# A change to a kernel

A Trainium2 kernel in raw Bass. Each change is traced through the code before it is run; then its result is given, and at the end why.

## The inputs

From the reference program:

~~~python
D_MODEL = 1024
BATCH = 1
SEQ = 256
DEPTH = 1
RET_HEADS = 4
RET_QK_DIM = 128
RET_V_DIM = 256
RET_CHUNK = 128
RET_QK_W = RET_HEADS * RET_QK_DIM
RET_V_W = RET_HEADS * RET_V_DIM
NA_HEADS = 8
NA_HEAD_DIM = 64
NA_W = NA_HEADS * NA_HEAD_DIM
GRID_W = 64
NA_WIN_ROWS = 8
NA_WIN_COLS = 16
NA_Q_BLOCK_COLS = 16
NA_K_BLOCK_COLS = 32
NA_REL_ROWS = 2 * NA_WIN_ROWS - 1
NA_REL_COLS = 2 * NA_WIN_COLS - 1
D_FF = 2816
RMS_EPS = 1e-6
ROPE_BASE = 10000.0
NEG_INF = -1e30
MIX_SPLITS = (RET_QK_W, RET_QK_W, RET_V_W, RET_V_W, NA_W, NA_W, NA_W, D_MODEL, D_MODEL)
MIX_IN_W = sum(MIX_SPLITS)
DEPTH_2 = 2
N_MIXERS = 2
N_MOBA_LAYERS = (DEPTH_2 + 1) // 2
N_DIFF_LAYERS = DEPTH_2 // 2
MOBA_HEAD_DIM = 64
MOBA_HEADS = D_MODEL // MOBA_HEAD_DIM
MOBA_BLOCK = 256
MOBA_TOPK = 3
MOBA_Q_CHUNK = 16
DIFF_HEAD_DIM = 64
DIFF_HEADS = D_MODEL // (2 * DIFF_HEAD_DIM)
DIFF_Q_BLOCK = 128
D_FF_2 = 4 * D_MODEL
ROPE_THETA = 500000.0
MOBA_ROT = MOBA_HEAD_DIM // 4
LN_EPS = 1e-5
def setup_inputs(seed=0):
    out = dict(first_inputs(seed))
    for name, value in second_inputs(seed + 1).items():
        if name != "x":
            out[name + "_2"] = value
    return out
def setup_inputs(seed=0):
    import zlib
    import numpy as np
    out = dict(_drawn_inputs(seed))
    spreads = {}
    factors = {'na_rel_bias': 8.0,
     'ffn2_post_norm': 3.357,
     'diff_lam_q1_2': 5.783,
     'diff_lam_k1_2': 4.168,
     'diff_lam_k2_2': 3.695,
     'diff_subln_g_2': 8.0}
    for name, (base, spread) in spreads.items():
        noise = np.random.default_rng([zlib.crc32(name.encode()), seed]).standard_normal(out[name].shape)
        drawn = base * np.exp(spread * noise) if base else spread * noise
        out[name] = __import__('jax').numpy.asarray(drawn.astype(out[name].dtype))
    for name, factor in factors.items():
        out[name] = (out[name] * factor).astype(out[name].dtype)
    return out
~~~

## The kernel

This version passes the check below. Parts that the changes do not touch are left out, as marked.

~~~python
from contextlib import ExitStack
from dataclasses import dataclass
from typing import Any
import math
import numpy as np
import concourse.bass as bass
from concourse import mybir
ALU = mybir.AluOpType
ACT = mybir.ActivationFunctionType
AX = mybir.AxisListType
F32 = mybir.dt.float32
F32R = mybir.dt.float32r
U32 = mybir.dt.uint32
I32 = mybir.dt.int32
P = 128
SEQ = 256
NT = SEQ // P
D = 1024
KD = D // P
BANK = 512
D_FF = 2816
FF_B = 256
N_FF = D_FF // FF_B
D_MLP = 4096
MLP_B = 512
N_MLP = D_MLP // MLP_B
UNIT = 2048
RING = 4
AHEAD = 3
RET_H, RET_DK, RET_DV = 4, 128, 256
NA_H, NA_D = 8, 64
GRID = 64
REL_R, REL_C = 15, 31
GRID_R = SEQ // GRID
REL_USED = 2 * GRID_R - 1
ROT = 8
HD = 64
RMS_EPS, LN_EPS, SUBLN_EPS = 1e-6, 1e-5, 1e-5
# ... lines 39 to 45 left out
N_MIX = len(MIX_BLOCKS)
QKV_BLOCKS = [("q", 0), ("k", 0), ("v", 0), ("q", 1), ("k", 1), ("v", 1)]
QKV_COL = {"q": 0, "k": D, "v": 2 * D}
U_FFN1 = 0
U_MIX = U_FFN1 + 3 * N_FF
U_FFN2 = U_MIX + 2 * N_MIX + 2 + 4 + 4
U_MOBA = U_FFN2 + 3 * N_FF
U_MLP1 = U_MOBA + 2 * len(QKV_BLOCKS) + 4
U_DIFF = U_MLP1 + 4 * N_MLP
U_MLP2 = U_DIFF + 2 * len(QKV_BLOCKS) + 4
# ... lines 56 to 61 left out
S_FFN1, S_MIX, S_FFN2, S_MOBA, S_MLP1, S_DIFF, S_MLP2 = range(7)
LAST_UNIT = {S_FFN1: U_MIX - 1, S_MIX: U_FFN2 - 1, S_FFN2: U_MOBA - 1, S_MOBA: U_MLP1 - 1, S_MLP1: U_DIFF - 1,
             S_DIFF: U_MLP2 - 1, S_MLP2: N_UNITS - 1}
CH_START = 0
CH_MIX = 8
CH_NA, CH_RET, CH_MERGED = 16, 20, 28
CH_FFN2, CH_MOBA = 36, 44
CH_MOBA_O, CH_MLP1, CH_DIFF, CH_DIFF_O, CH_MLP2 = 52, 60, 68, 76, 84
# ... lines 70 to 76 stand in the diff
             (None, ["O6", "W7"]), (None, ["O7"]), (None, ["T1"]), (14, []), (15, [])]
N_PIECE = 24
LOOP_STEPS = 4
@dataclass
class Count:
    base: int
    per: int = 0
    turn: Any = None
    def __add__(self, n):
        return Count(self.base + n, self.per, self.turn)
    def value(self, scale=1, plus=0):
        v = self.base * scale + plus
        return v if self.turn is None else self.turn * (self.per * scale) + v
    def slot(self, ring=RING):
        assert self.turn is None or self.per % ring == 0
        return self.base % ring
class Steps:
    def __init__(self, sem):
        self.sem, self.n = sem, 0
    def inc(self, ins):
        ins.then_inc(self.sem, 1)
        self.n += 1
    def wait(self, eng):
        eng.wait_ge(self.sem, self.n)
def two_blocks_kernel(nc, d, out):
    with ExitStack() as ctx:
        def sb(name, shape, dt=F32):
            return ctx.enter_context(nc.sbuf_tensor(name, shape, dt))
        def sem(name):
            return ctx.enter_context(nc.semaphore(name))
# ... lines 107 to 110 left out
        xT_hi = sb("xT_hi", [P, KD, SEQ], F32R)
        xT_lo = sb("xT_lo", [P, KD, SEQ], F32R)
# ... lines 113 to 117 left out
        ident = sb("ident", [P, P])
        ones = sb("ones", [P, P])
        vec_cols = sb("vec_cols", [P, 96])
        adab_cols = sb("adab_cols", [P, 96])
        mod_cols = sb("mod_cols", [P, 96])
        c_act = sb("c_act", [P, KD])
# ... lines 124 to 129 left out
        lam_prod = sb("lam_prod", [P, HD])
        subln = sb("subln", [P, P])
        na_mask = sb("na_mask", [P, GRID])
        sq = sb("sq", [P, NT])
# ... lines 134 to 143 stand in the diff
        bst = sb("bst", [P, NT, 2, 6])
        rel_dram = nc.dram_tensor("rel_scratch", (REL_USED * NA_H, GRID * P), F32, kind="Internal").ap()
        mod_dram = nc.dram_tensor("mod_scratch", (96, P), F32, kind="Internal").ap()
        ps = ctx.enter_context(nc.psum_tensor("ps", [P, 8 * BANK], F32))
        def bank(b, n=1):
            return ps[:, b * BANK:(b + n) * BANK]
        def part(off, n, t=None):
# ... lines 151 to 154 left out
        zt = part(2048, NT * D, NT)
# ... lines 156 to 167 left out
        bias = [part(10240, 512, NT), part(10752, 512, NT)]
# ... lines 169 to 176 left out
        o2 = part(8192, 2048, NT)
# ... lines 178 to 183 left out
        vec_rows, adab_rows = area[0:96, 0:P], area[0:96, P:2 * P]
        rel = area[0:REL_USED * NA_H, 11264 - P:11264]
        mod_rows = piece_acc[0:96, 0, 0:P]
        row_a, row_g, row_b = (aux[:, i * D:(i + 1) * D] for i in range(3))
# ... lines 188 to 193 left out
        w_landed = [sem(f"w_landed{i}") for i in range(RING)]
        w_hi, w_lo, w_used = sem("w_hi"), sem("w_lo"), sem("w_used")
        act_done, hid_done = sem("act_done"), sem("hid_done")
# ... lines 197 to 203 stand in the diff
        xsq_done, rstd_x_done = sem("xsq_done"), sem("rstd_x_done")
        proj_out = sem("proj_out")
        rot_done, headT, headT_out = sem("rot_done"), sem("headT"), sem("headT_out")
        mod_landed = [sem("mod_landed0"), sem("mod_landed1")]
# ... lines 208 to 214 stand in the diff
        exponent_done, decay_done = sem("exponent_done"), sem("decay_done")
        ret_s, ret_p, ret_y, ret_sq, ret_out = (sem("ret_" + n) for n in ("scores", "probs", "sums", "squares", "out"))
        gate_rg, gated, half_merged, merged = sem("gate_rg"), sem("gated"), sem("half_merged"), sem("merged")
        rel_zero, rel_in, rel_out, bias_in, bias_done = (
            sem(n) for n in ("rel_zero", "rel_in", "rel_out", "bias_in", "bias_done"))
        at_s, at_m, at_e, at_w, at_t, at_p, at_sq, at_o, at_out = (
            sem("at_" + n) for n in ("scores", "max", "exp", "weights", "weightsT", "weightsT_out", "squares",
                                     "outputs", "outputs_out"))
        mod_fin, mod_T, mod_row, mod_st = sem("mod_fin"), sem("mod_T"), sem("mod_row"), sem("mod_st")
        x_fin, stored = sem("x_fin"), sem("stored")
        block = ctx.enter_context(nc.Block())
        def chunk_off(s, k):
            if s in (S_FFN1, S_FFN2, S_MLP1):
                return (6, 0)[k // 4] * BANK + (k % 4) * SEQ
            return k * SEQ
        @block.sync
        def _(sp):
            def slot_free(u):
                if u.turn is not None or u.base >= RING:
                    sp.wait_ge(w_lo, u.value(1, 1 - RING))
            def unit(u, src, k):
                slot_free(u)
                dst = w_raw[:, u.slot(), :].rearrange("p (k n) -> p k n", k=k)
                sp.dma_start(dst, src).then_inc(w_landed[u.slot()], 32)
            def swiglu_in(u, w, i, half):
                slot_free(u)
                dst = w_raw[:, u.slot(), :].rearrange("p (k g f) -> p k g f", k=4, g=2)
                for g in range(2):
                    src = w[:, 4 * half:4 * half + 4, g, bass.ds(i.value(FF_B), FF_B)]
                    sp.dma_start(dst[:, :, g, :], src).then_inc(w_landed[u.slot()], 16)
            def swiglu(u0, w_in, w_out):
                w_in = w_in.rearrange("(k p) (g f) -> p k g f", p=P, g=2)
                w_out = w_out.rearrange("(b k p) n -> p b k n", p=P, k=2)
                def out_unit(u, i):
                    slot_free(u)
                    dst = w_raw[:, u.slot(), :].rearrange("p (k n) -> p k n", k=2)
                    src = w_out[:, bass.ds(i.value(), 1), :, :].rearrange("p b k n -> p (b k) n")
                    sp.dma_start(dst, src).then_inc(w_landed[u.slot()], 32)
# ... lines 253 to 264 left out
            def mlp(u0, layer):
# ... lines 266 to 269 left out
                def down(u, i, half):
                    src = w_dn[:, bass.ds(i.value(2, half), 1), :, :].rearrange("p b k n -> p (b k) n")
# ... lines 272 to 287 left out
            def qkv_out(u0, w_in, w_out):
                w_in = w_in.rearrange("(k p) n -> p k n", p=P)
                w_out = w_out.rearrange("(k p) n -> p k n", p=P)
                for b, (name, j) in enumerate(QKV_BLOCKS):
                    for half in range(2):
# ... lines 293 to 298 stand in the diff
                for half in range(2):
                    square(U_MIX + 2 * b + half, w_mix, MIX_COLS[name] // BANK + j, half)
            u = U_MIX + 2 * N_MIX
# ... lines 302 to 316 left out
            for t in range(NT):
                sp.wait_ge(x_fin, t + 1)
                sp.dma_start(out[0, t * P:(t + 1) * P, :], x[:, t, :]).then_inc(stored, 16)
            sp.wait_ge(stored, 16 * NT)
        @block.tensor
        def _(pe):
# ... lines 323 to 341 left out
            def down_unit(u, c0, first, last, tile0=False):
# ... lines 343 to 345 left out
                for t in range(NT):
                    tok = slice(t * P, (t + 1) * P)
                    for n in range(2):
                        col = slice(n * BANK, (n + 1) * BANK)
# ... lines 350 to 355 left out
            def transposes(src, col0, n, off0):
                for c in range(n):
                    for t in range(NT):
                        off = off0 + c * SEQ + t * P
                        mm = pe.transpose(ps[:, off:off + P], src[:, t, col0 + c * P:col0 + (c + 1) * P], ident[:, :])
                return mm
# ... lines 362 to 368 stand in the diff
                        if t == NT - 1:
                            mm.then_inc(chunksT, 1)
            def chunks_of(src, col0, n, off0):
                for c in range(n):
                    transposes(src, col0 + c * P, 1, off0 + c * SEQ).then_inc(chunksT, 1)
# ... lines 374 to 379 left out
            def piece_columns(p, i, col):
                pe.wait_ge(mod_step, p.value(KD, KD))
# ... lines 382 to 388 left out
            def swiglu(u0, b0, p0, ch):
# ... lines 390 to 417 left out
                pe.wait_ge(piece_out, p0 + N_FF + 1)
# ... lines 419 to 442 left out
            def proj(u0, pb, b, half, ch):
                if b >= 2 and half == 0:
                    pe.wait_ge(proj_out, pb + b - 1)
                pair = 4 + 2 * (b % 2)
                in_unit(Count(u0 + 2 * b + half), xT, 4 * half, [pair, pair + 1], half == 0, half == 1,
# ... lines 448 to 454 stand in the diff
            pe.wait_ge(ones_set, 1)
            swiglu(U_FFN1, B_FFN1, 0, CH_START)
# ... lines 457 to 550 left out
            pe.wait_ge(ch_lo, CH_RET + KD)
# ... lines 552 to 569 left out
            pe.transpose(ps[0:96, 4 * BANK:4 * BANK + P], mod_cols[:, :], ident[:, :]).then_inc(mod_T, 1)
            x_chunks(S_FFN2, x)
            pe.wait_ge(mod_row, 1)
            def attention(u0, pb, hb, ab, ch, ch_o, diff):
# ... lines 574 to 627 left out
                for slot, events in ATTENTION:
                    if slot is not None and slot < 12:
                        proj(u0, pb, slot // 2, slot % 2, ch)
                    elif slot is not None:
                        half, n = (slot - 12) // 2, (slot - 12) % 2
                        if slot == 12:
                            pe.wait_ge(proj_out, pb + 6)
                            pe.wait_ge(ch_lo, ch_o + 4)
# ... lines 636 to 647 left out
        def _(act):
            def split_hi(u):
                if u.turn is None and u.base >= N_UNITS:
                    return
                act.wait_ge(w_landed[u.slot()], u_landed(u))
                if u.turn is not None or u.base >= RING:
                    act.wait_ge(w_used, u.value(1, 1 - RING))
                act.activation(hi_w[:, u.slot(), :], w_raw[:, u.slot(), :], ACT.Copy).then_inc(w_hi, 1)
# ... lines 656 to 658 left out
            def chunk_his(first, n, off, dst, dst0, scale=None):
                for k in range(n):
                    act.wait_ge(chunksT, first + (k | 1) + 1)
                    src = ps[:, off(k):off(k) + SEQ]
                    act.activation(dst[:, dst0 + k, :], src, ACT.Copy,
                                   scale=1.0 if scale is None else scale[:, k:k + 1]).then_inc(ch_act, 1)
            def chunk_affine(s, j):
                first = CH_AFTER[s]
                for k in range(KD):
                    act.wait_ge(chunksT, first + (k | 1) + 1)
                    if k >= 2:
                        act.wait_ge(ch_lo, first + k - 1)
# ... lines 671 to 676 stand in the diff
                        act.wait_ge(tile0_done, s + 1)
                    else:
                        act.wait_ge(w_used, LAST_UNIT[s] + 1)
                    act.activation(zt[:, t, :], bank(base + 2 * t, 2), ACT.Square,
                                   accum_out=sq[:, t:t + 1]).then_inc(sq_done, 1)
# ... lines 682 to 688 stand in the diff
                def activation(b, i):
                    act.wait_ge(w_used, unit_of(b, i))
                    if b.turn is not None or i >= 1:
                        act.wait_ge(hid_done, b.value())
                    for t in range(NT):
                        pair = 4 + 2 * (i % 2)
                        ins = act.activation(act_s[:, t, 0:FF_B], ps[:, (pair + t) * BANK:(pair + t) * BANK + FF_B],
                                             ACT.Silu, scale=rstd_x[:, t:t + 1])
                    ins.then_inc(act_done, 1)
# ... lines 698 to 724 left out
            def mlp(u0, b0):
# ... lines 726 to 728 left out
                def activation(b, i):
                    act.wait_ge(w_used, units(b, i, 2 if i == 0 else 0))
                    if b.turn is not None or i >= 1:
                        act.wait_ge(hid_done, b.value())
                    pair = 4 + 2 * (i % 2)
                    act.activation(act_s, bank(pair, 2).rearrange("p (t n) -> p t n", t=NT), ACT.Relu)\
                       .then_inc(act_done, 1)
# ... lines 736 to 754 left out
                for i in range(N_MLP - 3, N_MLP - 1):
                    step(Count(u0 + 2 + 4 * i), Count(b0 + i), i)
                hidden_hi(Count(b0 + N_MLP - 1), N_MLP - 1)
                for half in range(2):
                    split_hi(Count(u0 + 4 * N_MLP - 2 + AHEAD + half))
# ... lines 760 to 775 stand in the diff
            x_squares(S_FFN1, 2)
            def mix_out(b):
                name, j = MIX_BLOCKS[b]
                act.wait_ge(w_used, U_MIX + 2 * b + 2)
# ... lines 780 to 790 left out
                col = slice(j * BANK, (j + 1) * BANK)
                for t in range(NT):
                    dst = {"rq": stage[0][:, t, :], "rk": stage[1][:, t, :], "nq": stage[0][:, t, :],
# ... lines 794 to 798 left out
            for slot in range(2 * N_MIX):
# ... lines 800 to 807 left out
                if 0 <= slot - 11 < RET_H:
# ... lines 809 to 813 left out
                    for t in range(NT):
                        off = (2 + h % 2) * BANK + t * RET_DV
                        ins = act.activation(squares_of[:, t, :], ps[:, off:off + RET_DV], ACT.Square,
                                             accum_out=head_sq[:, h % 2, t:t + 1])
# ... lines 818 to 851 left out
            act.activation(mod_rows[:, :], ps[0:96, 4 * BANK:4 * BANK + P], ACT.Copy).then_inc(mod_row, 1)
            chunk_affine(S_FFN2, 0)
            def attention(u0, pb, hb, ab, ch_o, diff):
                def project_out(b):
# ... lines 856 to 860 left out
                    for t in range(NT):
                        dst = v2[:, t, j * BANK:(j + 1) * BANK] if name == "v" else stage2[n % 2][:, t, :]
                        ins = act.activation(dst, bank(4 + 2 * (b % 2) + t), ACT.Copy)
                    ins.then_inc(proj_out, 1)
                def weights_out(c):
# ... lines 866 to 868 left out
                    act.activation(probsT[:, 0:n], ps[:, 2 * BANK:2 * BANK + n], ACT.Copy).then_inc(at_p, 1)
                def exps(c):
# ... lines 871 to 875 left out
                    for e in range(2):
                        for t in range(NT):
                            pr = probs[:, e * 3 * P:e * 3 * P + P] if t == 0 else probs[:, e * 3 * P + P:(e + 1) * 3 * P]
                            ins = act.activation(pr, pr, ACT.Exp, bias=top[:, e, t:t + 1],
                                                 accum_out=total[:, c % 2, 2 * e + t:2 * e + t + 1])
                    ins.then_inc(at_e, 1)
                def squares(c):
                    act.wait_ge(at_o, ab + c + 1)
                    act.wait_ge(at_sq, c)
                    act.wait_ge(at_out, ab + c)
# ... lines 886 to 895 stand in the diff
                        if event[0] == "W":
                            weights_out(int(event[1:]))
                    for event in before:
                        if event[0] == "S":
                            exps(int(event[1:]))
# ... lines 901 to 918 stand in the diff
        def _(vec):
            steps = Steps(vec_step)
            def then(ins):
                steps.inc(ins)
                steps.wait(vec)
            def split_lo(u):
                if u.turn is None and u.base >= N_UNITS:
                    return
                vec.wait_ge(w_hi, u.value(1, 1))
                vec.tensor_tensor(lo_w[:, u.slot(), :], w_raw[:, u.slot(), :], hi_w[:, u.slot(), :].bitcast(F32),
                                  ALU.subtract).then_inc(w_lo, 1)
            def chunk_los(first, n, off, hi, lo, dst0, scale=None):
                for k in range(n):
                    vec.wait_ge(ch_act, first + (k | 1) + 1)
                    src = ps[:, off(k):off(k) + SEQ]
                    h = hi[:, dst0 + k, :].bitcast(F32)
                    if scale is None:
                        ins = vec.tensor_tensor(lo[:, dst0 + k, :], src, h, ALU.subtract)
                    else:
                        ins = vec.scalar_tensor_tensor(out=lo[:, dst0 + k, :], in0=src, scalar=scale[:, k:k + 1],
                                                       in1=h, op0=ALU.mult, op1=ALU.subtract)
                    ins.then_inc(ch_lo, 1)
# ... lines 941 to 947 left out
            def rsqrt(dst, src, n, scale, eps):
                v, i, y, h = (newton[:, j, 0:n] for j in range(4))
                then(vec.tensor_scalar(v, src, scale, eps, ALU.mult, ALU.add))
                then(vec.tensor_scalar(i.bitcast(U32), v.bitcast(U32), 1, None, ALU.logical_shift_right))
                then(vec.tensor_scalar(y.bitcast(I32), i.bitcast(I32), -1.0, float(0x5F3759DF), ALU.mult, ALU.add))
                for step in range(3):
                    then(vec.tensor_tensor(h, y, y, ALU.mult))
                    then(vec.scalar_tensor_tensor(out=h, in0=h, scalar=-0.5, in1=v, op0=ALU.mult, op1=ALU.mult))
                    then(vec.scalar_tensor_tensor(out=dst if step == 2 else y, in0=h, scalar=1.5, in1=y,
                                                  op0=ALU.add, op1=ALU.mult))
            def x_factor(n):
                vec.wait_ge(xsq_done, NT * n)
                rsqrt(rstd_x[:, :], sq_x[:, :], NT, 1.0 / D, RMS_EPS)
                vec.engine_nop().then_inc(rstd_x_done, 1)
            def rms_update(s, n, base, row, weight):
                vec.wait_ge(sq_done, NT * (n + 1))
                rsqrt(rstd[:, :], sq[:, :], NT, 1.0 / D, RMS_EPS)
                vec.wait_ge(ld_row, 16 * (n + 1))
                for t in range(NT):
# ... lines 967 to 973 stand in the diff
                        vec.wait_ge(tile0_done, s + 1)
                        vec.wait_ge(ld_row, 16 * 3 * (n + 2))
# ... lines 976 to 979 left out
                    z = zt[:, t, :]
                    then(vec.tensor_tensor(z, bank(base + 2 * t, 2), row_a, ALU.mult))
                    then(vec.scalar_tensor_tensor(out=z, in0=x[:, t, :], scalar=ALPHA, in1=z, op0=ALU.mult, op1=ALU.add))
                    for c in range(2):
# ... lines 984 to 997 stand in the diff
                vec.tensor_tensor(hT_lo[:, 0:chunks, :], src.rearrange("p (c n) -> p c n", c=chunks),
                                  hT_hi[:, 0:chunks, :].bitcast(F32), ALU.subtract).then_inc(hidT_lo, 1)
            def piece_half(p, half):
# ... lines 1001 to 1005 left out
                for k in range(4):
# ... lines 1007 to 1010 left out
                    else:
                        vec.wait_ge(mod_step, p.value(KD, c))
# ... lines 1013 to 1015 left out
            def piece_result(p, i, col, more=0):
                vec.wait_ge(piece_cols, p.value(1, 1 + more))
                off = (5 + 2 * (i % 2)) * BANK + col
                vec.tensor_tensor(mod_cols[:, bass.ds(p.value(4), 4)], ps[:, off:off + 4],
                                  adab_cols[:, bass.ds(p.value(4), 4)], ALU.add).then_inc(piece_out, 1)
            def swiglu(u0, b0, p0):
# ... lines 1022 to 1052 left out
                with vec.Fori(0, (N_FF - 3) // LOOP_STEPS) as turn:
                    for j in range(LOOP_STEPS):
# ... lines 1055 to 1061 stand in the diff
                    if b.turn is not None or i >= 1:
                        vec.wait_ge(hidT, b.value())
# ... lines 1064 to 1075 left out
                with vec.Fori(0, (N_MLP - 4) // 2) as turn:
                    for j in range(2):
                        step(Count(u0 + 6 + 4 * j, 8, turn), Count(b0 + 1 + j, 2, turn), 1 + j)
# ... lines 1079 to 1086 stand in the diff
            for i in range(2):
                then(vec.tensor_tensor(lam_prod[:, :], lam_in[:, 2 * i, :], lam_in[:, 2 * i + 1, :], ALU.mult))
                ins = vec.tensor_reduce(lam[:, i:i + 1], lam_prod[:, :], AX.X, ALU.add)
# ... lines 1090 to 1102 stand in the diff
            then(vec.reciprocal(tmp, tmp))
            then(vec.tensor_tensor(s, z, tmp, ALU.mult))
# ... lines 1105 to 1111 left out
            then(vec.tensor_tensor(lam[:, 0:1], lam[:, 3:4], lam[:, 2:3], ALU.subtract))
            then(vec.tensor_scalar(lam[:, 0:1], lam[:, 0:1], -LAMBDA_INIT, None, ALU.add))
            then(vec.tensor_scalar(subln[:, :], subln[:, :], 1.0 - LAMBDA_INIT, None, ALU.mult))
            vec.wait_ge(c_done, 1)
# ... lines 1116 to 1121 stand in the diff
                if 0 <= slot - 15 < NA_H:
                    h = slot - 15
# ... lines 1124 to 1166 left out
                if slot in (5, 6, 10, 11):
# ... lines 1168 to 1171 left out
                    vec.scalar_tensor_tensor(out=decays[h % 2], in0=relu_t[1], scalar=decay[:, RET_H + h:RET_H + h + 1],
                                             in1=decay_tmp, op0=ALU.mult, op1=ALU.add).then_inc(exponent_done, 1)
# ... lines 1174 to 1180 stand in the diff
                                                head_rstd[:, t:t + 1], None, ALU.mult)
                    ins.then_inc(ret_out, 1)
                if slot in (16, 18):
# ... lines 1184 to 1186 left out
                    col = slice(j * BANK, (j + 1) * BANK)
                    vec.tensor_tensor(y_nat[:, :, col], y_nat[:, :, col], silu_rg[j], ALU.mult).then_inc(gated, 1)
                if 0 <= slot - 17 < NA_H:
# ... lines 1190 to 1192 left out
                    src = ps[:, 3 * BANK:3 * BANK + NT * NA_D].rearrange("p (t n) -> p t n", t=NT)
# ... lines 1194 to 1220 left out
            chunk_los(CH_MERGED, 4, lambda k: 6 * BANK + k * SEQ, hT_hi, hT_lo, 0)
            split_lo(Count(u + 5 + AHEAD))
            merge(1)
            split_lo(Count(u + 6 + AHEAD))
# ... lines 1225 to 1233 stand in the diff
            mods = mod_cols[:, :].rearrange("p (l g k) -> p l g k", l=2, g=6)
            for g in (1, 4):
                then(vec.tensor_scalar(mods[:, :, g:g + 2, :], mods[:, :, g:g + 2, :], 1.0, None, ALU.add))
# ... lines 1237 to 1240 left out
            for j in range(1, 4):
                layer, g = (0, 3) if j == 1 else (1, 3 * (j - 2))
                vec.tensor_tensor(aff_a[:, j, :], ln_g[:, j - 1, :], mods[:, layer, g + 1, :], ALU.mult)
                then(vec.tensor_tensor(aff_b[:, j, :], ln_b[:, j - 1, :], mods[:, layer, g + 1, :], ALU.mult))
                ins = vec.tensor_tensor(aff_b[:, j, :], aff_b[:, j, :], mods[:, layer, g, :], ALU.add)
# ... lines 1246 to 1251 stand in the diff
                    vec.wait_ge(proj_out, pb + 3 * (n // 2) + n % 2 + 1)
                    if n == 0:
                        vec.wait_ge(ld_tab, 16 * 5)
# ... lines 1255 to 1264 left out
                    vec.tensor_tensor(b, tm[2], tm[3], ALU.add).then_inc(rot_done, 1)
                def heads_out(n):
# ... lines 1267 to 1269 left out
                    dst = [q2T[0], k2T[0], q2T[1], k2T[1]][n]
                    vec.tensor_copy(dst, bank(0, 2).rearrange("p (c n) -> p c n", c=4)).then_inc(headT_out, 1)
                def scores(c):
# ... lines 1273 to 1276 left out
                    src = bank(0, 2).rearrange("p (e n) -> p e n", e=2)[:, :, 0:3 * P]
                    dst = probs.rearrange("p (e n) -> p e n", e=2)
# ... lines 1279 to 1284 left out
                def combine(c):
# ... lines 1286 to 1293 left out
                    for t in range(NT):
                        second = probs[:, 3 * P:6 * P][:, tiles[t]]
                        ins = vec.scalar_tensor_tensor(out=probs_w[:, tiles[t]], in0=second, scalar=inv[:, 2 + t:3 + t],
                                                       in1=probs_w[:, tiles[t]], op0=ALU.mult, op1=ALU.add)
                    ins.then_inc(at_w, 1)
                def outputs(c):
# ... lines 1300 to 1311 stand in the diff
                            vec.wait_ge(at_p, ab + c + 2)
                        then(vec.reciprocal(inv[:, :], total[:, c % 2, :]))
                        factor = inv[:, :].rearrange("p (e t) -> p e t", e=2).unsqueeze(3).broadcast_to([P, 2, NT, HD])
                        ins = vec.tensor_tensor(
                            o2[:, :, c * P:(c + 1) * P].rearrange("p t (e n) -> p e t n", e=2),
                            ps[:, off:off + 4 * HD].rearrange("p (e t n) -> p e t n", e=2, t=NT), factor, ALU.mult)
                    ins.then_inc(at_out, 1)
# ... lines 1319 to 1324 stand in the diff
                        n = int(event[1:])
                        if event[0] == "O":
# ... lines 1327 to 1352 stand in the diff
        def _(pool):
            pool.memset(ones[:, :], 1.0).then_inc(ones_set, 1)
# ... lines 1355 to 1365 stand in the diff
                const(lam_in[:, i, :], d[name].to_broadcast([P, HD]))
            const(subln[:, :], d["diff_subln_g_2"].to_broadcast([P, P]))
            const(na_mask[:, :], d["na_mask"])
            def row(dst, src):
                pool.dma_start(dst, src.to_broadcast([P, D])).then_inc(ld_row, 16)
            def modulation(layer):
                w = d["ada_w_2"][layer].rearrange("(k p) n -> p k n", p=P)
                p0 = layer * (N_PIECE // 2)
                def piece(p, i):
                    for half in range(2):
                        if p.turn is not None or p.base >= 1:
                            pool.wait_ge(mod_step, p.value(KD, 4 * half + 4 - KD))
                        dst = aux[:, half * UNIT:(half + 1) * UNIT].rearrange("p (k n) -> p k n", k=4)
                        src = w[:, 4 * half:4 * half + 4, bass.ds(i.value(BANK), BANK)]
                        pool.dma_start(dst, src).then_inc(mod_landed[half], 16)
# ... lines 1381 to 1391 left out
            pool.dma_start(rel_dram.rearrange("r (q c) -> r q c", c=P),
                           rel.unsqueeze(1).broadcast_to([REL_USED * NA_H, GRID, P])).then_inc(rel_out, 16)
            pool.wait_ge(rel_out, 16)
            def bias_of(h):
                if h >= 2:
                    pool.wait_ge(at_m, h - 1)
                for r in range(GRID_R):
                    src = bass.AP(tensor=rel_dram.tensor, offset=(h * REL_USED + GRID_R - 1 - r) * GRID * P + GRID - 1,
                                  ap=[[P - 1, GRID], [GRID * P, GRID_R], [1, GRID]])
                    rows = slice((r % 2) * GRID, (r % 2 + 1) * GRID)
                    dst = bias[h % 2][rows, r // 2, :].rearrange("p (k c) -> p k c", c=GRID)
                    pool.dma_start(dst, src).then_inc(bias_in, 16)
# ... lines 1404 to 1407 left out
            pool.wait_ge(mod_step, KD * N_PIECE // 2)
            row(row_a, d["mix_post_norm"])
            for i in range(2):
                pool.dma_start(relu_t[i], d["relu_t"][i]).then_inc(ld_tab, 16)
# ... lines 1412 to 1421 stand in the diff
            pool.dma_start(mod_dram, mod_rows[:, :]).then_inc(mod_st, 16)
            pool.wait_ge(mod_st, 16)
            for n, s in enumerate((S_MOBA, S_MLP1, S_DIFF, S_MLP2)):
                layer, j = n // 2, n % 2
                r0 = 48 * layer + 24 * j + 16
                row(row_a, mod_dram[r0:r0 + KD, :].rearrange("k p -> (k p)").unsqueeze(0))
                row(row_g, d["ln_g_2"][layer, j:j + 1, :])
                row(row_b, d["ln_b_2"][layer, j:j + 1, :])
# ... lines 1430 to 1436 stand in the diff
                    pool.tensor_tensor(x[:, t, :], x[:, t, :], row_b, ALU.add).then_inc(x_new, 1)
                pool.wait_ge(x_new, NT * (n + 1))
# ... lines 1439 to 1472 left out
~~~

## The check

Each version is built for the chip and then run in the instruction-level simulator with its race detector on. The run must end, and the outputs must be finite and agree with the reference within bounds. A version can fail by a data race, a semaphore race, a deadlock, NaN or inf, wrong values, a read of memory that it has not written, or a refusal by the build. The simulator fills memory that was never written with NaN and refuses most reads of bytes that still belong to an earlier tile. The race detector takes semaphore waits and drains, with what follows from them, as order. Queue order serves between TensorE's matmuls and transposes, except in the row-tile case below; on another engine it does not order a compute instruction's write after an earlier compute instruction's read, whatever the distance. It also counts as data races, when nothing orders them, two engines on one PSUM bank and 32-partition quadrant, reads included; two matmuls from different row tiles of one tiling mode into one bank and quadrant; and two Pool instructions in which different Q7 cores both read or both write the same 16 partitions, the cores being counted from each operand's start partition. A wait on an engine's compute instruction covers its earlier compute instructions. Most reads of SBUF or PSUM bytes last written under another tensor's name are refused, padding included.

## Change 1, to the kernel above

~~~diff
--- before.py
+++ after.py
@@ -70,7 +70,8 @@
 CH_AFTER = {-1: CH_START, S_FFN1: CH_MIX, S_MIX: CH_FFN2, S_FFN2: CH_MOBA, S_MOBA: CH_MLP1, S_MLP1: CH_DIFF,
             S_DIFF: CH_MLP2}
 C_F1, C_MIX, C_F2, C_C, C_LNG, C_LNB = 0, 8, 16, 24, 32, 64
-CONST_LOADS = 16 * 15
+VEC_LOADS = 16 * 7
+CONST_LOADS = 16 * 8
 ATTENTION = [(0, []), (1, []), (2, ["H0"]), (3, []), (4, ["H1"]), (5, ["S0"]), (6, ["W0", "S1"]),
              (7, ["O0", "W1", "S2"]), (8, ["O1", "W2", "S3"]), (9, ["O2", "W3", "H2"]), (10, ["O3", "H3"]),
              (11, ["T0", "S4"]), (12, ["W4", "S5"]), (13, ["O4", "W5", "S6"]), (None, ["O5", "W6", "S7"]),
@@ -134,10 +135,11 @@
         rstd = sb("rstd", [P, NT])
         sq_x = sb("sq_x", [P, NT])
         rstd_x = sb("rstd_x", [P, NT])
-        newton = sb("newton", [P, 4, NT])
+        newton = sb("newton", [P, 4, 4 * NT])
         moments = sb("moments", [P, NT, 2])
-        head_sq = sb("head_sq", [P, 2, NT])
-        head_rstd = sb("head_rstd", [P, NT])
+        head_sq = sb("head_sq", [P, 4, NT])
+        head_rstd = sb("head_rstd", [P, 4 * NT])
+        shift = sb("shift", [P, 1])
         top = sb("top", [P, 2, NT])
         total = sb("total", [P, 2, 4])
         inv = sb("inv", [P, 4])
@@ -197,7 +199,8 @@
         hidT, hidT_hi, hidT_lo = sem("hidT"), sem("hidT_hi"), sem("hidT_lo")
         tile0_done = sem("tile0_done")
         sq_done = sem("sq_done")
-        norm_done = sem("norm_done")
+        norm_done = [sem("norm_done0"), sem("norm_done1")]
+        shift_done = sem("shift_done")
         chunksT = sem("chunksT")
         ch_act, ch_lo = sem("ch_act"), sem("ch_lo")
         x_new = sem("x_new")
@@ -208,7 +211,7 @@
         mod_step = sem("mod_step")
         piece_cols, piece_out = sem("piece_cols"), sem("piece_out")
         vec_step, act_step, pool_step = sem("vec_step"), sem("act_step"), sem("pool_step")
-        ld_x, ld_const, ld_row, ld_tab = sem("ld_x"), sem("ld_const"), sem("ld_row"), sem("ld_tab")
+        ld_x, ld_vec, ld_const, ld_row, ld_tab = sem("ld_x"), sem("ld_vec"), sem("ld_const"), sem("ld_row"), sem("ld_tab")
         ones_set = sem("ones_set")
         vecT, vec_out, c_done = sem("vecT"), sem("vec_out"), sem("c_done")
         small_exp, small_in = sem("small_exp"), sem("small_in")
@@ -293,6 +296,7 @@
                         square(u0 + 2 * b + half, w_in, QKV_COL[name] // BANK + j, half)
                 for i in range(4):
                     square(u0 + 2 * len(QKV_BLOCKS) + i, w_out, i % 2, i // 2)
+            sp.wait_ge(ld_x, 16 * NT)
             swiglu(U_FFN1, d["ffn1_w_in"][0], d["ffn1_w_out"][0])
             w_mix = d["w_mix_in"][0].rearrange("(k p) n -> p k n", p=P)
             for b, (name, j) in enumerate(MIX_BLOCKS):
@@ -362,7 +366,7 @@
             def x_chunks(s, src):
                 for t in range(NT):
                     if s >= 0:
-                        pe.wait_ge(norm_done, NT * s + t + 1)
+                        pe.wait_ge(norm_done[t], s + 1)
                     for k in range(KD):
                         off = chunk_off(s, k) + t * P
                         mm = pe.transpose(ps[:, off:off + P], src[:, t, k * P:(k + 1) * P], ident[:, :])
@@ -448,7 +452,7 @@
                         ch if b == 0 else None)
             pe.wait_ge(ld_x, 16 * (NT + 1))
             x_chunks(-1, x)
-            pe.wait_ge(ld_const, CONST_LOADS)
+            pe.wait_ge(ld_vec, VEC_LOADS)
             pe.transpose(ps[:, 6 * BANK:6 * BANK + 96], vec_rows[:, :], ident[0:96, 0:96])
             pe.transpose(ps[:, 7 * BANK:7 * BANK + 96], adab_rows[:, :], ident[0:96, 0:96]).then_inc(vecT, 1)
             pe.wait_ge(vec_out, 1)
@@ -671,6 +675,10 @@
                     off = chunk_off(s, k)
                     act.activation(affine[k % 2], ps[:, off:off + SEQ], ACT.Identity, scale=aff_a[:, j, k:k + 1],
                                    bias=aff_b[:, j, k:k + 1]).then_inc(ch_act, 1)
+            def normalise_tile0(n):
+                act.wait_ge(shift_done, n + 1)
+                act.activation(zt[:, 0, :], zt[:, 0, :], ACT.Identity, scale=rstd[:, 0:1], bias=shift[:, :])\
+                   .then_inc(norm_done[0], 1)
             def out_squares(s, base):
                 for t in range(NT):
                     if t == 0:
@@ -682,7 +690,7 @@
             def x_squares(s, n):
                 for t in range(NT):
                     if s >= 0:
-                        act.wait_ge(norm_done, NT * s + t + 1)
+                        act.wait_ge(norm_done[t], s + 1)
                     act.activation(zt[:, t, :], x[:, t, :], ACT.Square,
                                    accum_out=sq_x[:, t:t + 1]).then_inc(xsq_done, 1)
             def swiglu(u0, b0, n):
@@ -760,16 +768,22 @@
             for t in range(NT):
                 act.dma_start(x[:, t, :], d["x"][0, t * P:(t + 1) * P, :]).then_inc(ld_x, 16)
             act.dma_start(ident[:, :], d["ident"]).then_inc(ld_x, 16)
-            act.wait_ge(ld_x, 16 * (NT + 1))
+            def vector(dst, src):
+                act.dma_start(dst, src).then_inc(ld_vec, 16)
+            for col, name in ((C_F1, "ffn1_pre_norm"), (C_MIX, "mix_pre_norm"), (C_F2, "ffn2_pre_norm"), (C_C, "c_2")):
+                vector(vec_rows[col:col + KD, :], d[name].rearrange("o (k p) -> (o k) p", p=P))
+            vector(vec_rows[C_LNG:C_LNG + 4 * KD, :], d["ln_g_2"].rearrange("l j (k p) -> (l j k) p", p=P))
+            vector(vec_rows[C_LNB:C_LNB + 4 * KD, :], d["ln_b_2"].rearrange("l j (k p) -> (l j k) p", p=P))
+            vector(adab_rows[:, :], d["ada_b_2"].rearrange("l (k p) -> (l k) p", p=P))
+            act.wait_ge(vec_out, 1)
+            chunk_his(CH_START, KD, lambda k: chunk_off(-1, k), xT_hi, 0, vec_cols[:, C_F1:C_F1 + KD])
+            for u in range(AHEAD):
+                split_hi(Count(u))
             x_squares(-1, 1)
+            act.activation(c_act[:, :], vec_cols[:, C_C:C_C + KD], ACT.Silu).then_inc(c_done, 1)
             act.wait_ge(small_in, 2)
             act.activation(dk[:, 1, :], dk[:, 0, :], ACT.Exp, scale=-1.0).then_inc(small_exp, 1)
             act.activation(lam[:, 2:4], lam[:, 0:2], ACT.Exp).then_inc(small_exp, 1)
-            for u in range(AHEAD):
-                split_hi(Count(u))
-            act.wait_ge(vec_out, 1)
-            chunk_his(CH_START, KD, lambda k: chunk_off(-1, k), xT_hi, 0, vec_cols[:, C_F1:C_F1 + KD])
-            act.activation(c_act[:, :], vec_cols[:, C_C:C_C + KD], ACT.Silu).then_inc(c_done, 1)
             swiglu(U_FFN1, B_FFN1, 1)
             out_squares(S_FFN1, 0)
             chunk_his(CH_MIX, KD, lambda k: chunk_off(S_FFN1, k), xT_hi, 0, vec_cols[:, C_MIX:C_MIX + KD])
@@ -886,10 +900,15 @@
                     for t in range(NT):
                         off = 3 * BANK + SEQ + t * P
                         ins = act.activation(squares_of[:, t, 0:P], ps[:, off:off + P], ACT.Square,
-                                             accum_out=head_sq[:, 0, t:t + 1])
+                                             accum_out=head_sq[:, c % 4, t:t + 1])
                     ins.then_inc(at_sq, 1)
                 before = []
                 for slot, events in ATTENTION:
+                    for event in before:
+                        if event[0] == "T":
+                            half = int(event[1:])
+                            base = 4 * BANK if half == 0 else 0
+                            chunk_his(ch_o + 4 * half, 4, lambda k: base + k * SEQ, xT_hi, 4 * half)
                     if slot is not None and 2 <= slot <= 12 and slot % 2 == 0:
                         project_out(slot // 2 - 1)
                     for event in before:
@@ -901,18 +920,17 @@
                     for event in before:
                         if event[0] == "O" and diff:
                             squares(int(event[1:]))
-                        if event[0] == "T":
-                            half = int(event[1:])
-                            base = 4 * BANK if half == 0 else 0
-                            chunk_his(ch_o + 4 * half, 4, lambda k: base + k * SEQ, xT_hi, 4 * half)
                     if slot is not None:
                         split_hi(Count(u0 + slot + AHEAD))
                     before = events
             attention(U_MOBA, PB_MOBA, 4, NA_H, CH_MOBA_O, False)
+            normalise_tile0(0)
             chunk_affine(S_MOBA, 1)
             mlp(U_MLP1, B_MLP1)
+            normalise_tile0(1)
             chunk_affine(S_MLP1, 2)
             attention(U_DIFF, PB_DIFF, 8, NA_H + 8, CH_DIFF_O, True)
+            normalise_tile0(2)
             chunk_affine(S_DIFF, 3)
             mlp(U_MLP2, B_MLP2)
         @block.vector
@@ -967,7 +985,7 @@
                     then(vec.scalar_tensor_tensor(out=zt[:, t, :], in0=bank(base + 2 * t, 2), scalar=rstd[:, t:t + 1],
                                                   in1=row, op0=ALU.mult, op1=ALU.mult))
                     vec.scalar_tensor_tensor(out=x[:, t, :], in0=zt[:, t, :], scalar=weight, in1=x[:, t, :],
-                                             op0=ALU.mult, op1=ALU.add).then_inc(norm_done, 1)
+                                             op0=ALU.mult, op1=ALU.add).then_inc(norm_done[t], 1)
             def layer_norm(s, n, base):
                 for t in range(NT):
                     if t == 0:
@@ -984,14 +1002,19 @@
                         ins = vec.bn_stats(bst[:, t, c, :], zt[:, t, c * BANK:(c + 1) * BANK])
                     then(ins)
                     then(vec.bn_aggr(moments[:, t, :], bst[:, t, :, :].rearrange("p c n -> p (c n)")))
-                    rsqrt(rstd[:, t:t + 1], moments[:, t, 1:2], 1, 1.0, LN_EPS)
-                    ins = vec.tensor_scalar(z, z, moments[:, t, 0:1], rstd[:, t:t + 1], ALU.subtract, ALU.mult)
-                    if s != S_MLP2:
-                        ins.then_inc(norm_done, 1)
-                        continue
-                    then(ins)
-                    then(vec.tensor_tensor(z, z, row_g, ALU.mult))
-                    vec.tensor_tensor(x[:, t, :], z, row_b, ALU.add).then_inc(x_fin, 1)
+                rsqrt(rstd[:, :], moments[:, :, 1], NT, 1.0, LN_EPS)
+                if s != S_MLP2:
+                    vec.scalar_tensor_tensor(out=shift[:, :], in0=moments[:, 0, 0:1], scalar=-1.0, in1=rstd[:, 0:1],
+                                             op0=ALU.mult, op1=ALU.mult).then_inc(shift_done, 1)
+                    vec.tensor_scalar(zt[:, 1, :], zt[:, 1, :], moments[:, 1, 0:1], rstd[:, 1:2], ALU.subtract,
+                                      ALU.mult).then_inc(norm_done[1], 1)
+                    return
+                for t in range(NT):
+                    z = zt[:, t, :]
+                    then(vec.scalar_tensor_tensor(out=z, in0=z, scalar=moments[:, t, 0:1], in1=row_g,
+                                                  op0=ALU.subtract, op1=ALU.mult))
+                    vec.scalar_tensor_tensor(out=x[:, t, :], in0=z, scalar=rstd[:, t:t + 1], in1=row_b,
+                                             op0=ALU.mult, op1=ALU.add).then_inc(x_fin, 1)
             def hidden_lo(b, i, chunks):
                 vec.wait_ge(hidT_hi, b.value(1, 1))
                 src = ps[:, (4 + 2 * (i % 2)) * BANK:(4 + 2 * (i % 2)) * BANK + chunks * SEQ]
@@ -1055,7 +1078,6 @@
                         step(Count(u0 + 8 + 3 * j, 3 * LOOP_STEPS, turn), Count(b0 + 2 + j, LOOP_STEPS, turn), 2 + j)
                 hidden_lo(Count(b0 + N_FF - 1), N_FF - 1, 2)
                 piece_result(Count(p0 + N_FF), 0, 0)
-                split_lo(Count(u0 + 3 * N_FF - 1 + AHEAD))
             def mlp(u0, b0):
                 def product(b, i):
                     vec.wait_ge(act_done, b.value(1, 1))
@@ -1079,8 +1101,14 @@
                 for i in range(N_MLP - 3, N_MLP - 1):
                     step(Count(u0 + 2 + 4 * i), Count(b0 + i), i)
                 hidden_lo(Count(b0 + N_MLP - 1), N_MLP - 1, 4)
-                for half in range(2):
-                    split_lo(Count(u0 + 4 * N_MLP - 2 + AHEAD + half))
+                split_lo(Count(u0 + 4 * N_MLP - 2 + AHEAD))
+            vec.wait_ge(vecT, 1)
+            then(vec.tensor_copy(vec_cols[:, :], ps[:, 6 * BANK:6 * BANK + 96]))
+            vec.tensor_copy(adab_cols[:, :], ps[:, 7 * BANK:7 * BANK + 96]).then_inc(vec_out, 1)
+            chunk_los(CH_START, KD, lambda k: chunk_off(-1, k), xT_hi, xT_lo, 0, vec_cols[:, C_F1:C_F1 + KD])
+            for u in range(AHEAD):
+                split_lo(Count(u))
+            x_factor(1)
             vec.wait_ge(ld_const, CONST_LOADS)
             then(vec.tensor_scalar(dk[:, 5, :], decay[:, :], -1.0, None, ALU.mult))
             vec.tensor_tensor(dk[:, 0, :], decay[:, :], dk[:, 5, :], ALU.max).then_inc(small_in, 1)
@@ -1090,13 +1118,6 @@
                 if i == 0:
                     then(ins)
             ins.then_inc(small_in, 1)
-            vec.wait_ge(vecT, 1)
-            then(vec.tensor_copy(vec_cols[:, :], ps[:, 6 * BANK:6 * BANK + 96]))
-            vec.tensor_copy(adab_cols[:, :], ps[:, 7 * BANK:7 * BANK + 96]).then_inc(vec_out, 1)
-            for u in range(AHEAD):
-                split_lo(Count(u))
-            chunk_los(CH_START, KD, lambda k: chunk_off(-1, k), xT_hi, xT_lo, 0, vec_cols[:, C_F1:C_F1 + KD])
-            x_factor(1)
             vec.wait_ge(small_exp, 2)
             z, s, w, acc, tmp = dk[:, 1, :], dk[:, 2, :], dk[:, 3, :], dk[:, 4, :], dk[:, 5, :]
             then(vec.tensor_scalar(tmp, z, 2.0, None, ALU.add))
@@ -1116,6 +1137,7 @@
             swiglu(U_FFN1, B_FFN1, 0)
             rms_update(S_FFN1, 0, 0, row_ffn, 0.5)
             chunk_los(CH_MIX, KD, lambda k: chunk_off(S_FFN1, k), xT_hi, xT_lo, 0, vec_cols[:, C_MIX:C_MIX + KD])
+            split_lo(Count(U_MIX + AHEAD - 1))
             x_factor(2)
             vec.wait_ge(ld_tab, 16 * 3)
             for slot in range(2 * N_MIX):
@@ -1174,7 +1196,7 @@
                 if 0 <= slot - 11 < RET_H:
                     h = slot - 11
                     vec.wait_ge(ret_sq, h + 1)
-                    rsqrt(head_rstd[:, :], head_sq[:, h % 2, :], NT, 1.0 / RET_DV, RMS_EPS)
+                    rsqrt(head_rstd[:, 0:NT], head_sq[:, h % 2, :], NT, 1.0 / RET_DV, RMS_EPS)
                     for t in range(NT):
                         off = (2 + h % 2) * BANK + t * RET_DV
                         ins = vec.tensor_scalar(y_nat[:, t, h * RET_DV:(h + 1) * RET_DV], ps[:, off:off + RET_DV],
@@ -1225,9 +1247,9 @@
             split_lo(Count(u + 7 + AHEAD))
             chunk_los(CH_MERGED + 4, 4, lambda k: k * SEQ, xT_hi, xT_lo, 4)
             split_lo(Count(u + 8 + AHEAD))
-            split_lo(Count(u + 9 + AHEAD))
             rms_update(S_MIX, 1, 4, row_a, 1.0)
             chunk_los(CH_FFN2, KD, lambda k: chunk_off(S_MIX, k), xT_hi, xT_lo, 0, vec_cols[:, C_F2:C_F2 + KD])
+            split_lo(Count(U_FFN2 + AHEAD - 1))
             x_factor(3)
             swiglu(U_FFN2, B_FFN2, N_PIECE // 2)
             vec.wait_ge(piece_out, N_PIECE)
@@ -1246,6 +1268,7 @@
             ins.then_inc(mod_fin, 1)
             rms_update(S_FFN2, 2, 0, row_ffn, 0.5)
             chunk_splits(S_FFN2)
+            split_lo(Count(U_MOBA + AHEAD - 1))
             def attention(u0, pb, hb, ab, ch_o, diff):
                 def rotate(n):
                     buf = stage2[n % 2]
@@ -1300,12 +1323,15 @@
                     off = 3 * BANK + SEQ
                     if diff:
                         vec.wait_ge(at_sq, c + 1)
-                        rsqrt(head_rstd[:, :], head_sq[:, 0, :], NT, 1.0 / P, SUBLN_EPS)
-                        for t in range(NT):
-                            ins = vec.scalar_tensor_tensor(out=o2[:, t, c * P:(c + 1) * P],
-                                                           in0=ps[:, off + t * P:off + (t + 1) * P],
-                                                           scalar=head_rstd[:, t:t + 1], in1=subln[:, :],
-                                                           op0=ALU.mult, op1=ALU.mult)
+                        ins = vec.tensor_tensor(o2[:, :, c * P:(c + 1) * P],
+                                                ps[:, off:off + NT * P].rearrange("p (t n) -> p t n", t=NT),
+                                                subln[:, :].unsqueeze(1).broadcast_to([P, NT, P]), ALU.mult)
+                        if c % 4 == 3:
+                            then(ins)
+                            rsqrt(head_rstd[:, :], head_sq.rearrange("p c t -> p (c t)"), 4 * NT, 1.0 / P, SUBLN_EPS)
+                            four = o2[:, :, (c - 3) * P:(c + 1) * P].rearrange("p t (c n) -> p t c n", c=4)
+                            factor = head_rstd.rearrange("p (c t) -> p t c", t=NT).unsqueeze(3)
+                            ins = vec.tensor_tensor(four, four, factor.broadcast_to([P, NT, 4, P]), ALU.mult)
                     else:
                         vec.wait_ge(at_o, ab + c + 1)
                         if c % 4 < 3:
@@ -1319,6 +1345,11 @@
                 before = []
                 for slot, events in ATTENTION:
                     for event in before:
+                        if event[0] == "T":
+                            n = int(event[1:])
+                            base = 4 * BANK if n == 0 else 0
+                            chunk_los(ch_o + 4 * n, 4, lambda k: base + k * SEQ, xT_hi, xT_lo, 4 * n)
+                    for event in before:
                         if event[0] == "S":
                             scores(int(event[1:]))
                     for event in before:
@@ -1327,26 +1358,26 @@
                             outputs(n)
                         if event[0] == "H":
                             heads_out(n)
-                        if event[0] == "T":
-                            base = 4 * BANK if n == 0 else 0
-                            chunk_los(ch_o + 4 * n, 4, lambda k: base + k * SEQ, xT_hi, xT_lo, 4 * n)
                     if slot in (2, 4, 8, 10):
                         rotate((2, 4, 8, 10).index(slot))
                     for event in before:
                         if event[0] == "S" and diff:
                             combine(int(event[1:]))
-                    if slot is not None:
+                    if slot is not None and slot < 15:
                         split_lo(Count(u0 + slot + AHEAD))
                     before = events
             attention(U_MOBA, PB_MOBA, 4, NA_H, CH_MOBA_O, False)
             layer_norm(S_MOBA, 0, 4)
             chunk_splits(S_MOBA)
+            split_lo(Count(U_MLP1 + AHEAD - 1))
             mlp(U_MLP1, B_MLP1)
             layer_norm(S_MLP1, 1, 0)
             chunk_splits(S_MLP1)
+            split_lo(Count(U_DIFF + AHEAD - 1))
             attention(U_DIFF, PB_DIFF, 8, NA_H + 8, CH_DIFF_O, True)
             layer_norm(S_DIFF, 2, 4)
             chunk_splits(S_DIFF)
+            split_lo(Count(U_MLP2 + AHEAD - 1))
             mlp(U_MLP2, B_MLP2)
             layer_norm(S_MLP2, 3, 0)
         @block.gpsimd
@@ -1355,11 +1386,6 @@
             pool.memset(rel[:, :], 0.0).then_inc(rel_zero, 1)
             def const(dst, src):
                 pool.dma_start(dst, src).then_inc(ld_const, 16)
-            for col, name in ((C_F1, "ffn1_pre_norm"), (C_MIX, "mix_pre_norm"), (C_F2, "ffn2_pre_norm"), (C_C, "c_2")):
-                const(vec_rows[col:col + KD, :], d[name].rearrange("o (k p) -> (o k) p", p=P))
-            const(vec_rows[C_LNG:C_LNG + 4 * KD, :], d["ln_g_2"].rearrange("l j (k p) -> (l j k) p", p=P))
-            const(vec_rows[C_LNB:C_LNB + 4 * KD, :], d["ln_b_2"].rearrange("l j (k p) -> (l j k) p", p=P))
-            const(adab_rows[:, :], d["ada_b_2"].rearrange("l (k p) -> (l k) p", p=P))
             const(decay[:, 0:RET_H], d["ret_decay_fwd"].to_broadcast([P, RET_H]))
             const(decay[:, RET_H:2 * RET_H], d["ret_decay_bwd"].to_broadcast([P, RET_H]))
             for i, name in enumerate(("diff_lam_q1_2", "diff_lam_k1_2", "diff_lam_q2_2", "diff_lam_k2_2")):
@@ -1412,10 +1438,10 @@
             pool.dma_start(rot1.rearrange("p c t n -> p (c t n)"), d["rot1"]).then_inc(ld_tab, 16)
             for h in range(NA_H):
                 bias_of(h)
-            pool.wait_ge(norm_done, NT * (S_MIX + 1))
+            pool.wait_ge(norm_done[1], S_MIX + 1)
             row(row_ffn, d["ffn2_post_norm"])
             modulation(1)
-            pool.wait_ge(norm_done, NT * (S_FFN2 + 1))
+            pool.wait_ge(norm_done[1], S_FFN2 + 1)
             pool.dma_start(causal, d["causal"]).then_inc(ld_tab, 16)
             pool.dma_start(rot2.rearrange("p c t n -> p (c t n)"), d["rot2"]).then_inc(ld_tab, 16)
             pool.wait_ge(mod_row, 1)
@@ -1430,7 +1456,7 @@
                 if s == S_MLP2:
                     continue
                 for t in range(NT):
-                    pool.wait_ge(norm_done, NT * s + t + 1)
+                    pool.wait_ge(norm_done[t], s + 1)
                     pool.wait_ge(ld_row, 16 * 3 * (n + 2))
                     pool.tensor_tensor(x[:, t, :], zt[:, t, :], row_g, ALU.mult).then_inc(pool_step, 1)
                     pool.wait_ge(pool_step, NT * n + t + 1)
~~~

### Trace

1. Hunks in order.
 - Constants: `VEC_LOADS = 16 * 7`, `CONST_LOADS = 16 * 8`.
 - Buffers: `newton` to [P,4,8], `head_sq` to [P,4,2], `head_rstd` to [P,8], new `shift` [P,1].
 - Semaphores: `norm_done` becomes two; `shift_done` and `ld_vec` are new.
 - SP: `sp.wait_ge(ld_x, 16 * NT)` ahead of the weight stream.
 - PE: `norm_done[t]`; `ld_vec` ahead of the vector transposes.
 - ACT: `normalise_tile0`; seven vector loads move to its queue; the start is reordered; squares go to `head_sq[:, c % 4]`; T chunks come first in a slot.
 - - Vector: the stage-end `split_lo` moves later; the start is reordered; the layer norm is batched; the diff heads' `head_rstd` factor is applied per four heads; T chunks come first.
 - Pool: seven loads gone; waits use the split `norm_done`.

2. Load counts. The ACT `vector` calls are four in the loop, then LNG, LNB and ada_b: seven, 112. The remaining `const` calls are two decays, four lambdas, subln and na_mask: eight, 128. Rows written are 0..31, 32..63 and 64..95 of `vec_rows`, and 96 rows of `adab_rows` (2 layers x 48), so the transposes read only written bytes. Vector still waits `ld_const` at 128 before `decay`, `lam_in` and `subln`. Both waits ask for the full total of their semaphore.

3. The SP wait. ACT issues, without a wait between them, `x[:, 0, :]`, `x[:, 1, :]` and `ident`, each with `.then_inc(ld_x, 16)`. The total is 48. PE waits `16 * (NT + 1)` = 48, which is all three. The new line waits 16 * 2 = 32. Can different increments meet it? x0 and x1 reach 32; so do x0 and ident, or x1 and ident, or mixtures of engine completions.
 The Trainium skill (DMA: Bandwidth & Descriptors) says completion is not FIFO per issuing engine, and that with two DMAs in flight on one semaphore an intermediate wait can pass on the later DMA's completions. So ident's 16 is not ordered after this wait, nor before it. SP reads neither `x` nor `ident`; the wait only delays the weight stream, so no data depends on it. As semaphore use, however, it is a wait at a partial count with an unordered third increment.

4. Is the same shape present elsewhere and harmless? `vec.wait_ge(ld_tab, 16 * 3)` follows `relu_t` twice and `rot1`. The fourth and fifth loads (`causal`, `rot2`) are issued after `pool.wait_ge(norm_done[1], S_FFN2 + 1)`, which lies downstream of that Vector wait, so only the first three can meet it. The Pool wait `ld_row` at `16 * 3 * (n + 2)` is 96 for n = 0: three earlier rows and the three just issued, the full count. `w_landed` is one semaphore per ring slot, and `mod_landed` one per half. Nothing of this kind separates ident from the SP wait: ACT issues ident straight after the x loads, and no ACT instruction waits on SP between them. The finding stands.

5. ACT start without its `ld_x` wait. `x_squares(-1, 1)` reads `x`. ACT first waits `vec_out` 1; Vector gives that after `vecT`; PE gives `vecT` after `ld_x` 48. The read is ordered. Is there a cycle? Vector: vecT, vec_out, `chunk_los`, three `split_lo`, `x_factor(1)`, then `small_in`. ACT: vec_out, `chunk_his`, three `split_hi`, squares, `c_done`, then the wait on `small_in` 2. Each wait's producer comes earlier in the other queue, so there is no deadlock.

6. Moved splits. FFN1: removed U+33-1+3 = U_MIX+2; added `U_MIX + AHEAD - 1` = U_MIX+2. Mix: u+9+3, with U_FFN2 = u+10, is U_FFN2+2. Attention: slot 15 gave u0+18 = next+2, now guarded by `slot < 15` and added after. MLP: 32-2+3+1 = 34 = next+2. FFN2's is added after `chunk_splits(S_FFN2)`. At the end of MLP2 the index passes N_UNITS and returns. The sequence of `w_lo` is unchanged. The current stage needs only units up to its last, all split already, so the delay blocks no norm. The removed wait on `w_hi` is followed by `sq_done` in `rms_update`, and by `tile0_done` in `layer_norm`; where PE increments the latter is left out.

7. Batched layer norm. `then` follows each `bn_aggr`, so `moments[:, :, 1]`, two values with step 2, is complete before `rsqrt`. `shift` = (-mean0) * rstd0; ACT computes zt0*rstd0 + shift = (z-mean)*rstd, the same value. `shift_done` is 1, 2, 3 for n = 0, 1, 2, matching `n + 1`. `norm_done[0]` gets three increments from Vector (stages 0..2), then ACT's fourth for S_MOBA = 3. The later one follows `shift_done`, itself after Vector's third, so the waits at `s + 1` are each met by one producer. The final layer computes ((z-mean)*g)*rstd+b, equal to before.

8. Diff heads. `squares(c)` fills slot c % 4 after `at_out` reaches `ab + c`; for c = 4 that follows the scaling at c = 3, which reads all four slots. `head_sq` flattens as c*2+t and `factor` is rearranged to t, c: indices agree. `then(ins)` at c = 3 covers the earlier o2 writes on Vector before the in-place multiply. `newton` holds n = 8 in its 8 columns. The PSUM operand is the only PSUM input of the multiply, which the Trainium skill (PSUM page) allows. Values agree: ps * subln * rstd.

9. T chunks first. T0 is an event of slot 11 and is handled by ACT and Vector in slot 12. It writes `xT_hi` chunks 0..3; its `chunksT` wait covers PE's earlier projection reads of slot 11. Banks 4 and 5 belonged to projection 4, copied out in slot 10; projection 5 uses 6 and 7. ACT's `project_out(5)` now follows, and PE needs it only at slot 12, `proj_out` pb+6. PE's own waits before T0 are left out; the printed lines give no cycle.

10. Weighing. Arithmetic, counts and orders close everywhere except at `sp.wait_ge(ld_x, 16 * NT)`, whose 32 can be reached by any two of three unordered DMAs. It is met at the very start and on every schedule as a property of the program. The result should be correct in value, but the race detector is expected to stop the version there with a semaphore race. The remaining doubt is whether the detector counts ACT's queue as ordering the three completions.

Verdict before the run: it fails with a semaphore race (chance of passing: 27 in 100).

### Result

The version failed with a semaphore race.

~~~text
SemaphoreRace: SP (I-53) waits for semaphore $135 ld_x >= 32, which can be met by Activation (I-5757) (incremented it to 16), Activation (I-5758) (incremented it to 32) and also by Activation (I-5758) (incremented it to 32), Activation (I-5759) (incremented it to 48): on hardware the wait may pass after either.
~~~

## Trying a fix

Step 3 found this fault. SP (I-53) waits for `ld_x` at 32; Activation's I-5757, I-5758 and I-5759 are the two `x` loads and `ident`, reaching 48. The wait must count all three, as PE's does; one line supplies that without another semaphore.

~~~diff
--- before.py
+++ after.py
@@ -297,5 +297,5 @@
                 for i in range(4):
                     square(u0 + 2 * len(QKV_BLOCKS) + i, w_out, i % 2, i // 2)
-            sp.wait_ge(ld_x, 16 * NT)
+            sp.wait_ge(ld_x, 16 * (NT + 1))
             swiglu(U_FFN1, d["ffn1_w_in"][0], d["ffn1_w_out"][0])
             w_mix = d["w_mix_in"][0].rearrange("(k p) n -> p k n", p=P)
~~~

At 48 the SP wait needs every increment that `ld_x` ever receives, so none is left over to meet it early. ACT issues the three loads without waiting on SP, so no cycle arises, and the weight stream still starts behind `x`. The remaining risk is a second fault that the first stop hid, in the batched norm, the split `norm_done` or the reordered T chunks; the printed lines show none, which makes a pass likely. Chance of passing: 83 in 100.

The patched version passed the check.

The run confirms that a wait for the full total removes the race and that the check finds no other fault behind it; the patched version was not run on a chip. The patch cures the fault. It gives up the overlap of the `ident` load with the first weight loads. "The wait must count all three" is too strong: `ident` on a semaphore of its own, with PE's wait split to match, would also close it.

## Why change 1 failed

The rule that decides is the checker's: a wait for at least a count is a race when an increment that it did not count can stand in for one that it counted and is ordered neither after the wait nor after the increments that it counted. The Trainium skill (DMA: Bandwidth & Descriptors) gives the ground: completion is not FIFO per issuing engine. The kernel before the change had no SP wait there, and its printed `ld_x` waits asked for the full 48.

On a chip the wait really can pass early, but SP's weight loads read neither `x` nor `ident`, and the readers stay ordered: PE waits for 48, and ACT reads `x` after `vec_out`, which follows PE's wait. An early pass would only start the weight stream sooner, so only the checker objects; not run on a chip.

The trace in hindsight. Step 3 decided it. Its "SP reads neither `x` nor `ident`" is too broad: SP stores `x` to `out` at the end, but only after `x_fin`, so the conclusion about the start stands. Other recounts that hold are 112 and 128 in step 2 and U_MIX+2 and next+2 in step 6. Step 10's doubt, whether ACT's queue orders the three completions, is settled: the checker does not take it so. Steps 6 and 9 left PE's increments and waits to omitted lines; the patched version, which keeps those changes, passed the check.

To carry over. When a change adds a wait on a semaphore shared by several DMAs in flight, count every load that can be outstanding at that point and ask for their full total, or give the subset its own semaphore, or order each load that the wait does not count after the wait or after the loads that it counts.
